# Reordering of the final residual add, output transposes and output stores over more PSUM banks

A Trainium2 kernel in raw Bass, reviewed for correctness before it was run.

## The reference

~~~python
import functools
import jax, jax.numpy as jnp
from jax import lax
import numpy as np
D_MODEL = 1024
BATCH = 1
SEQ = 1024
DEPTH = 1
DEC_BATCH = 8
DEC_SEQ = 1
PAST_LEN = 512
PAGE_SIZE = 128
HEAD_DIM = 64
DIL_GROUPS = ((128, 1), (512, 4), (2048, 16))
HEADS_PER_GROUP = 4
N_ATTN_HEADS = HEADS_PER_GROUP * len(DIL_GROUPS)
ATTN_W = N_ATTN_HEADS * HEAD_DIM
ATTN_OUT_W = HEADS_PER_GROUP * HEAD_DIM
STRIDE_STEPS = 128
CHUNK = 128
SG_GROUPS = 4
SG_GROUP_W = 128
SG_W = SG_GROUPS * SG_GROUP_W
D_FF = -(-8 * D_MODEL // (3 * 256)) * 256
IN_W = 3 * ATTN_W + 2 * SG_W + 2 * D_MODEL
EPS = 1e-6
SCALE = HEAD_DIM ** -0.5
NEG = -1e30
kernel_name = 'gated_dilated_attn_gmlp_decoder_step'
def _rmsnorm(x, g):
    xf = x.astype(jnp.float32)
    y = xf * lax.rsqrt(jnp.mean(xf * xf, axis=-1, keepdims=True) + EPS)
    return (y * g.astype(jnp.float32)).astype(x.dtype)
def _layernorm(x, g, b):
    xf = x.astype(jnp.float32)
    mu = jnp.mean(xf, axis=-1, keepdims=True)
    xc = xf - mu
    y = xc * lax.rsqrt(jnp.mean(xc * xc, axis=-1, keepdims=True) + EPS)
    return (y * g.astype(jnp.float32) + b.astype(jnp.float32)).astype(x.dtype)
def _to_residue(a, dil):
    n, s = a.shape[:2]
    rest = a.shape[2:]
    return a.reshape(n, s // dil, dil, *rest).swapaxes(1, 2).reshape(n * dil, s // dil, *rest)
def _from_residue(a, dil, n):
    m = a.shape[1]
    rest = a.shape[2:]
    return a.reshape(n, dil, m, *rest).swapaxes(1, 2).reshape(n, m * dil, *rest)
def _band_attn(q, k, v):
    n, L, H, hd = q.shape
    blk = STRIDE_STEPS
    nb = -(-L // blk)
    pad = nb * blk - L
    qb = jnp.pad(q, ((0, 0), (0, pad), (0, 0), (0, 0))).reshape(n, nb, blk, H, hd)
    def two_blocks(a):
        ab = jnp.pad(a, ((0, 0), (blk, pad), (0, 0), (0, 0))).reshape(n, nb + 1, blk, H, hd)
        return jnp.concatenate([ab[:, :-1], ab[:, 1:]], axis=2)
    kw, vw = two_blocks(k), two_blocks(v)
    s = jnp.einsum('nbqhd,nbkhd->nbhqk', qb, kw).astype(jnp.float32) * SCALE
    qi = jnp.arange(blk)[:, None]
    ki = jnp.arange(2 * blk)[None, :]
    dist = qi + blk - ki
    kpos = jnp.arange(nb)[:, None, None] * blk - blk + ki[None]
    valid = ((dist >= 0) & (dist <= blk))[None] & (kpos >= 0)
    s = jnp.where(valid[None, :, None], s, NEG)
    lse = jax.nn.logsumexp(s, axis=-1)
    p = jnp.exp(s - lse[..., None])
    o = jnp.einsum('nbhqk,nbkhd->nbqhd', p.astype(v.dtype), vw).reshape(n, nb * blk, H, hd)[:, :L]
    lse = lse.transpose(0, 1, 3, 2).reshape(n, nb * blk, H)[:, :L]
    return o, lse
def _merge_groups(outs, lses):
    o = jnp.stack(outs, 0).astype(jnp.float32)
    w = jax.nn.softmax(jnp.stack(lses, 0), axis=0)
    y = jnp.sum(w[..., None] * o, axis=0)
    return y.reshape(y.shape[0], y.shape[1], ATTN_OUT_W).astype(outs[0].dtype)
def _dilated_prompt(q, k, v):
    n, s = q.shape[:2]
    outs, lses, rows = [], [], []
    for gi, (win, dil) in enumerate(DIL_GROUPS):
        hs = slice(gi * HEADS_PER_GROUP, (gi + 1) * HEADS_PER_GROUP)
        qg, kg, vg = q[:, :, hs], k[:, :, hs], v[:, :, hs]
        o, lse = _band_attn(_to_residue(qg, dil), _to_residue(kg, dil), _to_residue(vg, dil))
        outs.append(_from_residue(o, dil, n))
        lses.append(_from_residue(lse, dil, n))
        keep = min(win, s)
        rows.append(jnp.stack([kg[:, s - keep:], vg[:, s - keep:]], axis=2))
    return _merge_groups(outs, lses), rows
def _dilated_sample(q, k, v, bufs):
    t = q.shape[1]
    outs, lses, rows = [], [], []
    for gi, (win, dil) in enumerate(DIL_GROUPS):
        hs = slice(gi * HEADS_PER_GROUP, (gi + 1) * HEADS_PER_GROUP)
        qg, kg, vg = q[:, :, hs], k[:, :, hs], v[:, :, hs]
        buf = bufs[gi]
        L = buf.shape[1]
        kc = jnp.concatenate([buf[:, :, 0].astype(kg.dtype), kg], axis=1)
        vc = jnp.concatenate([buf[:, :, 1].astype(vg.dtype), vg], axis=1)
        idx = L + jnp.arange(t)[:, None] - jnp.arange(STRIDE_STEPS + 1)[None, :] * dil
        valid = idx >= 0
        idxc = jnp.maximum(idx, 0)
        kgat = jnp.take(kc, idxc, axis=1)
        vgat = jnp.take(vc, idxc, axis=1)
        s = jnp.einsum('nthd,ntkhd->nthk', qg, kgat).astype(jnp.float32) * SCALE
        s = jnp.where(valid[None, :, None, :], s, NEG)
        lse = jax.nn.logsumexp(s, axis=-1)
        p = jnp.exp(s - lse[..., None])
        outs.append(jnp.einsum('nthk,ntkhd->nthd', p.astype(vg.dtype), vgat))
        lses.append(lse)
        rows.append(jnp.stack([kg, vg], axis=2))
    return _merge_groups(outs, lses), rows
def _spatial_mix(vs, w_sg, b_sg):
    n, t, _ = vs.shape
    nc = -(-t // CHUNK)
    pad = nc * CHUNK - t
    vb = jnp.pad(vs, ((0, 0), (0, pad), (0, 0))).reshape(n, nc, CHUNK, SG_GROUPS, SG_GROUP_W)
    w = w_sg * jnp.tril(jnp.ones((CHUNK, CHUNK), w_sg.dtype))
    mixed = jnp.einsum('gts,ncsgd->nctgd', w, vb) + b_sg.T[None, None, :, :, None]
    return mixed.reshape(n, nc * CHUNK, SG_W)[:, :t]
def _layer(x, core, g_mp, g_mq, g_fp, g_fq, w_in, lvg, lvb, w_sg, b_sg, w_pa, w_pb, w_o, w_g, w_u, w_d):
    n, t, _ = x.shape
    h = _rmsnorm(x, g_mp)
    z = h @ w_in
    a = ATTN_W
    splits = [a, 2 * a, 3 * a, 3 * a + SG_W, 3 * a + 2 * SG_W, 3 * a + 2 * SG_W + D_MODEL]
    q, k, v, u, vs, ga, gb = jnp.split(z, splits, axis=-1)
    q = q.reshape(n, t, N_ATTN_HEADS, HEAD_DIM)
    k = k.reshape(n, t, N_ATTN_HEADS, HEAD_DIM)
    v = v.reshape(n, t, N_ATTN_HEADS, HEAD_DIM)
    o_a, rows = core(q, k, v)
    vs = _layernorm(jax.nn.gelu(vs), lvg, lvb)
    o_b = jax.nn.gelu(u) * _spatial_mix(vs, w_sg, b_sg)
    m = jax.nn.sigmoid(ga) * (o_a @ w_pa) + jax.nn.sigmoid(gb) * (o_b @ w_pb)
    x = x + _rmsnorm(m @ w_o, g_mq)
    h = _rmsnorm(x, g_fp)
    f = (jax.nn.silu(h @ w_g) * (h @ w_u)) @ w_d
    x = x + _rmsnorm(f, g_fq)
    return x, rows, vs
def setup_inputs(seed: int = 0) -> dict:
    key = jax.random.key(seed)
    ks = jax.random.split(key, 24)
    f32 = jnp.float32
    def nrm(k, shape, scale):
        return jax.random.normal(k, shape, f32) * scale
    def gain(k, shape):
        return 1.0 + 0.05 * jax.random.normal(k, shape, f32)
    cache_len = [min(w, PAST_LEN) for (w, _) in DIL_GROUPS]
    return {
        'x_prompt': nrm(ks[0], (BATCH, SEQ, D_MODEL), 1.0),
        'x_sample': nrm(ks[1], (DEC_BATCH, DEC_SEQ, D_MODEL), 1.0),
        'cache_win0': nrm(ks[2], (DEPTH, DEC_BATCH, cache_len[0], 2, HEADS_PER_GROUP, HEAD_DIM), 1.0),
        'cache_win1': nrm(ks[3], (DEPTH, DEC_BATCH, cache_len[1], 2, HEADS_PER_GROUP, HEAD_DIM), 1.0),
        'cache_win2': nrm(ks[4], (DEPTH, DEC_BATCH, cache_len[2], 2, HEADS_PER_GROUP, HEAD_DIM), 1.0),
        'g_mix_pre': gain(ks[5], (DEPTH, D_MODEL)),
        'g_mix_post': gain(ks[6], (DEPTH, D_MODEL)),
        'g_ffn_pre': gain(ks[7], (DEPTH, D_MODEL)),
        'g_ffn_post': gain(ks[8], (DEPTH, D_MODEL)),
        'w_in': nrm(ks[9], (DEPTH, D_MODEL, IN_W), D_MODEL ** -0.5),
        'ln_v_g': gain(ks[10], (DEPTH, SG_W)),
        'ln_v_b': nrm(ks[11], (DEPTH, SG_W), 0.02),
        'w_sg': nrm(ks[12], (DEPTH, SG_GROUPS, CHUNK, CHUNK), 0.5 * CHUNK ** -0.5),
        'b_sg': 1.0 + nrm(ks[13], (DEPTH, SG_GROUPS, CHUNK), 0.1),
        'w_proj_attn': nrm(ks[14], (DEPTH, ATTN_OUT_W, D_MODEL), ATTN_OUT_W ** -0.5),
        'w_proj_sg': nrm(ks[15], (DEPTH, SG_W, D_MODEL), SG_W ** -0.5),
        'w_out': nrm(ks[16], (DEPTH, D_MODEL, D_MODEL), D_MODEL ** -0.5),
        'w_gate': nrm(ks[17], (DEPTH, D_MODEL, D_FF), D_MODEL ** -0.5),
        'w_up': nrm(ks[18], (DEPTH, D_MODEL, D_FF), D_MODEL ** -0.5),
        'w_down': nrm(ks[19], (DEPTH, D_FF, D_MODEL), D_FF ** -0.5),
    }
def reference(x_prompt, x_sample, cache_win0, cache_win1, cache_win2, g_mix_pre, g_mix_post, g_ffn_pre, g_ffn_post, w_in, ln_v_g, ln_v_b, w_sg, b_sg, w_proj_attn, w_proj_sg, w_out, w_gate, w_up, w_down):
    yp, ys = x_prompt, x_sample
    rows_p = [[], [], []]
    rows_s = [[], [], []]
    sg_rows = []
    for l in range(DEPTH):
        lw = (g_mix_pre[l], g_mix_post[l], g_ffn_pre[l], g_ffn_post[l], w_in[l], ln_v_g[l], ln_v_b[l],
              w_sg[l], b_sg[l], w_proj_attn[l], w_proj_sg[l], w_out[l], w_gate[l], w_up[l], w_down[l])
        yp, rp, _ = _layer(yp, _dilated_prompt, *lw)
        core_s = functools.partial(_dilated_sample, bufs=(cache_win0[l], cache_win1[l], cache_win2[l]))
        ys, rs, vs_s = _layer(ys, core_s, *lw)
        for gi in range(len(DIL_GROUPS)):
            rows_p[gi].append(rp[gi])
            rows_s[gi].append(rs[gi])
        sg_rows.append(vs_s)
    return (yp, ys,
            jnp.stack(rows_p[0]), jnp.stack(rows_p[1]), jnp.stack(rows_p[2]),
            jnp.stack(rows_s[0]), jnp.stack(rows_s[1]), jnp.stack(rows_s[2]),
            jnp.stack(sg_rows))
_drawn_inputs = setup_inputs
def setup_inputs(seed=0):
    import zlib
    import numpy as np
    out = dict(_drawn_inputs(seed))
    spreads = {}
    factors = {'ln_v_b': 2.759}
    for name, (base, spread) in spreads.items():
        noise = np.random.default_rng([zlib.crc32(name.encode()), seed]).standard_normal(out[name].shape)
        drawn = base * np.exp(spread * noise) if base else spread * noise
        out[name] = __import__('jax').numpy.asarray(drawn.astype(out[name].dtype))
    for name, factor in factors.items():
        out[name] = (out[name] * factor).astype(out[name].dtype)
    return out
~~~

## The kernel before

This version passed the check below.

Parts that the change does not touch are left out, as marked.

~~~python
from contextlib import ExitStack
import concourse.bass as bass
from concourse import mybir
ALU = mybir.AluOpType
ACT = mybir.ActivationFunctionType
F32 = mybir.dt.float32
F32R = mybir.dt.float32r
BF16 = mybir.dt.bfloat16
I32 = mybir.dt.int32
P = 128
D = 1024
KD = D // P
SEQ = 1024
NS = 8
NT = SEQ + NS
TG = NT // 3
HD = 64
SLOTS = 4
GROUPS = 3
AW = 768
SGW = 512
FF = 2816
KF = FF // P
U_COL, V_COL = 3 * AW, 3 * AW + SGW
GA_COL = 3 * AW + 2 * SGW
GB_COL = GA_COL + D
DIL = (1, 4, 16)
CKEYS = (128, 128, 32)
EPS = 1e-6
SCALE = HD ** -0.5
NEG = -1e30
STAGES = [("uv", 8, 8), ("qkv0", 9, 9), ("pb", 4, 8), ("gb0", 4, 4), ("qkv1", 9, 9), ("gb1", 4, 4),
# ... lines 33 to 39 left out
UNITS = _u
FG = 4
ROUNDS = KF // FG
WT = 6
X_TURNS = [(0, 2), (1, 0), (1, 2), (2, 0), (2, 2), (3, 0), (3, 2), (4, 0), (4, 2)]
# ... lines 45 to 63 left out
def build(nc, A, O):
    ctx = ExitStack()
    sem = lambda name: ctx.enter_context(nc.semaphore(name))
    base = (nc.sbuf_base + 31) // 32 * 32
    RB = KD * NT * 4
    R = [base + RB * i for i in range(5)]
    W = base + 5 * RB
    R4 = base + 4 * RB
    X = R4 + RB
    W = nc.sbuf_usable_end // 32 * 32 - 6 * 4096
    XEND = W
# ... lines 75 to 80 left out
    with ctx:
# ... lines 82 to 152 left out
        assert _o <= VTO, (_o, VTO)
        nt_, _o = at("nt_", [P, 3, TG], F32, X)
        sg, _ = at("sg", [P, NT], F32, _o)
        xre = [at(f"xre{i}", [P, D], F32, R[1] + 4096 * i)[0] for i in range(8)]
        xres, _ = at("xres", [P, D], F32, X)
        acc, _o = at("acc", [P, 3, TG], F32, X + 6 * TG * 4)
        diag, _o = at("diag", [P, 3, P], F32, _o)
        sq, _o = at("sq", [P, 2, TG], F32, _o)
        assert _o <= VTO, (_o, VTO)
        diag2, _ = at("diag2", [P, 3, P], F32, VTO)
        r2, _ = at("r2", [P, 3, TG], F32, X + 6 * TG * 4)
        yt, _ = at("yt", [P, 8, D], F32, R4)
        bank = [nc.alloc_psum_tensor(f"bank{i}", [P, 512], F32) for i in range(3)]
        psA = nc.alloc_psum_tensor("psA", [P, 512], F32)
        psB = nc.alloc_psum_tensor("psB", [P, 512], F32)
        psC = nc.alloc_psum_tensor("psC", [P, 512], F32)
        psT = [nc.alloc_psum_tensor(f"psT{i}", [P, 512], F32) for i in range(2)]
        psR = [psA, psB]
        psX = [psT, psR]
        gbank, psO = bank[0:2], bank[2]
        w_in_s = [sem(f"w_landed{i}") for i in range(2)]
        w_hi_s, w_lo_s = sem("w_hi_done"), sem("w_lo_done")
        full = [sem(f"bank_full{i}") for i in range(3)]
        free = [sem(f"bank_free{i}") for i in range(3)]
        dve_s, act_s, pool_s = sem("dve_step"), sem("act_step"), sem("pool_step")
        x_in = [sem(f"x_landed{i}") for i in range(9)]
        gpre_in, small_in, gains_in = sem("g_pre_landed"), sem("small_landed"), sem("gains_landed")
        ident_s, masks_s, gains_t, gains_s = sem("ident_done"), sem("masks_done"), sem("gains_turned"), sem("gains_done")
        x_sq, x_v, x_sd, x_g, x_h, x_t, x_hi, x_lo = [sem("x_" + s) for s in (
            "squared", "var", "sd", "gained", "scaled", "turned", "hi", "lo")]
        uv_s = sem("uv_copied")
        tril_s, ws_t, ws_c = sem("w_sg_masked"), sem("w_sg_turned"), sem("w_sg_copied")
        ln_u, ln_v, ln_t, ln_var, ln_sd, ln_n, ln_mix, ln_o, ln_hi, ln_lo, ln_w, ln_wt = [sem("ln_" + s) for s in (
            "gelu_u", "gelu_v", "turned", "var", "sd", "normalised", "mixed", "gated", "hi", "lo", "weighted", "wturned")]
        sgv_out = sem("sg_v_stored")
        kv_t, kv_d = sem("kv_turned"), sem("kv_stored")
        kv_c = [sem("kv_copied_act"), sem("kv_copied_dve")]
# ... lines 190 to 192 left out
        sk_in = [sem(f"k_cache_landed{i}") for i in range(4)]
        sv_in = sem("v_cache_landed")
        s_qz, s_kt, s_kc, s_sc, s_self, s_sst, s_rows, s_ssr, s_exp, s_pn, s_pt, s_ptc, s_pv, s_oa, s_nt, s_nc, s_out = [
            sem("s_" + s) for s in ("queries", "k_turned", "k_copied", "scores", "self", "scores_out", "rows", "rows_out",
                                    "exp", "probs", "probs_turned", "probs_out", "pv", "o_out", "new_turned", "new_out",
                                    "new_stored")]
        oa_h, oa_s, m_t, m_h, m_l, ga_s = sem("oa_hi"), sem("oa_lo"), sem("m_sum"), sem("m_hi"), sem("m_lo"), sem("ga_tanh")
        xr_in = [sem(f"x_again{i}") for i in range(9)]
        xr_t = sem("x_again_turned")
        xr_c = [sem("x_again_copied_act"), sem("x_again_copied_dve")]
        y1_s, y1_q, y1_a = sem("y1_copied"), sem("y1_squared"), sem("y1_summed")
        n_s, n_v, n_sd, n_d, n_b = [[sem(f"norm{i}_{name}") for i in range(3)] for name in ("sum", "var", "sd", "diag", "spread")]
        r2_s = sem("norm1_copied")
        iota_s, far_s = sem("iota_done"), sem("m_far_started")
        x1_t, x1_s, x1_q, x1_a = sem("x1_term"), sem("x1_done"), sem("x1_squared"), sem("x1_summed")
        f_t, f_h, f_l = sem("f_scaled"), sem("f_hi"), sem("f_lo")
        ff_sg, ff_h, ff_l = sem("ff_silu"), sem("ff_hi"), sem("ff_lo")
        y2_q, y2_a = sem("y2_squared"), sem("y2_sq_summed")
        z_t, z_turn, z_out = sem("z_term"), sem("z_turned"), sem("z_stored")
        z_s = [sem("z_done_dve"), sem("z_done_pool")]
        z_c = [sem("z_copied_act"), sem("z_copied_dve")]
        block = ctx.enter_context(nc.Block())
        tgc = [slice(TG * t, TG * t + TG) for t in range(3)]
        NOFF = (0, P, TG - P)
        TILES_OF = (3, 6, 9)
        def chunks(w, r0, kc, c0, width):
            return w[r0:r0 + kc * P, bass.ds(c0, width)].rearrange("(k p) c -> p k c", p=P)
        @block.sync
        def _(sp):
            w_in = A["w_in"][0]
            def load_w(u, par, src, kc):
                if not isinstance(u, int) or u >= 2:
                    sp.wait_ge(w_lo_s, u - 1)
                sp.dma_start(w_raw[par][:].rearrange("p (k c) -> p k c", k=kc), src).then_inc(w_in_s[par], 16)
            xp = A["x_prompt"][0].rearrange("(t p) d -> t p d", p=P)
            xs = A["x_sample"].rearrange("b s d -> (b s) d")
            for t in range(8):
# ... lines 230 to 254 left out
            def store_kv(pair):
                sp.wait_ge(kv_c[0], 6 * (pair + 1))
                sp.wait_ge(kv_c[1], 5 * (pair + 1))
                for g, name in enumerate(("kv_prompt_g0", "kv_prompt_g1", "kv_prompt_g2")):
                    for kv in range(2):
                        dst = O[name][0, 0, :, kv, 2 * pair:2 * pair + 2, :].rearrange("s h d -> s (h d)")
                        src = vtok if kv else kst
                        for half in ((0, 1) if g == 2 else (1,)):
                            for r in range(4):
# ... lines 264 to 267 left out
                                if g == 0:
                                    sp.dma_start(dst[r:P:4, :], src[96:128, tile, :]).then_inc(kv_d, 16)
                                else:
                                    first = 512 * half if g == 2 else 0
                                    sp.dma_start(dst[first + r:first + 512:4, :], src[:, tile, :]).then_inc(kv_d, 16)
            load_qkv(0)
            for i in range(4):
# ... lines 275 to 289 left out
            def load_k(kk):
# ... lines 291 to 293 left out
                if kk >= 4:
                    sp.wait_ge(s_kt, kk - 3)
                sp.dma_start(kraw[0:ck, kk % 4, :], rows[:, 0, :]).then_inc(sk_in[kk % 4], 16)
                sp.dma_start(cv[0:ck, kk, :], rows[:, 1, :]).then_inc(sv_in, 16)
            for i in range(8):
                u = U0["ga"] + i
# ... lines 300 to 316 left out
            def x_again(t):
                rows, dst = (P, xre[t]) if t < 8 else (NS, xres)
                sp.dma_start(dst[0:rows, :], xp[t] if t < 8 else xs).then_inc(xr_in[t], 16)
            for i in range(8):
                u = U0["wo"] + i
# ... lines 322 to 325 left out
                    for t in range(3 * i - 3, 3 * i):
                        x_again(t)
            wg, wu, wd = A["w_gate"][0], A["w_up"][0], A["w_down"][0]
            with sp.Fori(0, ROUNDS) as i:
                for j in range(FG):
                    u = U0["ffn"] + 12 * i + 2 * j
                    load_w(u, 0, chunks(wg, 0, 8, 512 * i + P * j, P), 8)
                    load_w(u + 1, 1, chunks(wu, 0, 8, 512 * i + P * j, P), 8)
                for j in range(4):
                    u = U0["ffn"] + 12 * i + 8 + j
                    load_w(u, j % 2, wd[bass.ds(512 * i, 512), 256 * j:256 * j + 256].rearrange("(k p) c -> p k c", p=P), 4)
            u = U0["tail"]
            for j in range(2):
                load_w(u + 2 * j, 0, chunks(wg, 0, 8, 512 * ROUNDS + P * j, P), 8)
                load_w(u + 2 * j + 1, 1, chunks(wu, 0, 8, 512 * ROUNDS + P * j, P), 8)
            for j in range(2):
                load_w(u + 4 + j, j, chunks(wd, 512 * ROUNDS, 2, 512 * j, 512), 2)
            yp = O["y_prompt"][0].rearrange("(t p) d -> t p d", p=P)
            for t in range(9):
                sp.wait_ge(z_c[0], t + 1 + min(t + 1, 5))
                if t >= 5:
                    sp.wait_ge(z_c[1], t - 4)
                dst = yp[t] if t < 8 else O["y_sample"].rearrange("b s d -> (b s) d")
                sp.dma_start(dst, yt[0:P if t < 8 else NS, t % 8, :]).then_inc(z_out, 16)
            sp.wait_ge(z_out, 144)
            sp.wait_ge(kv_d, 16 * 64)
            sp.wait_ge(s_out, 48)
            sp.wait_ge(sgv_out, 16)
        @block.tensor
        def _(pe):
            mm = nc.tensor.matmul
            def turn(out, in_):
                k = in_.shape[0]
                return nc.tensor.transpose(out, in_, ident[0:k, 0:k])
            def product3(out, par, ws, hi, lo, k, tg, first, last):
                mm(out[:, 0:TG], w_hi[par][:, ws], hi[:, k, tgc[tg]], start=first, stop=False)
                mm(out[:, 0:TG], w_hi[par][:, ws], lo[:, k, tgc[tg]], start=False, stop=False)
                return mm(out[:, 0:TG], w_lo[par][:, ws], hi[:, k, tgc[tg]], start=False, stop=last)
            def job(m, par, b, tg, kc, width, hi, lo, out=None, wait=True, aside=None):
                if wait:
                    pe.wait_ge(free[tg], m + 1)
                for k in range(kc):
                    if aside and k in aside:
                        aside[k]()
                    ws = slice(width * k + P * b, width * k + P * b + P)
                    ins = product3(out or bank[tg], par, ws, hi, lo, k, tg, k == 0, k == kc - 1)
                return ins.then_inc(full[tg], 1)
            def unit(u, m, par, kc, hi, lo, before=None, after=None):
                pe.wait_ge(w_lo_s, u + 1)
# ... lines 375 to 382 left out
            def pair(U, M, hi, lo, after_pair, before=None, aside={}):
                for n in range(6):
# ... lines 385 to 393 left out
                    else:
                        pe.wait_ge(free[n], M + 1)
                    job(M + j, (U + j) % 2, 0, tg, 8, P, hi, lo, bank[n % 3], wait=False, aside=aside.get(n))
            def after_pair(M):
                return lambda tg: pe.wait_ge(free[(3 + tg) // 2], M + (3 + tg) % 2 + 2)
            pe.sem_inc(at_s, 3)
            pe.sem_inc(at_t1, 2)
# ... lines 401 to 403 left out
            def first_pair(tg):
                for j in range(2):
# ... lines 406 to 409 left out
                    if n >= 3:
                        pe.wait_ge(free[(n - 3) // 2], (n - 3) % 2 + 2)
                    job(j, j, 0, tg, 8, P, h_hi, h_lo, bank[n % 3], wait=False)
            for t in range(9):
                src, rows = (xin[t], P) if t < 8 else (xins, NS)
# ... lines 415 to 423 left out
            pe.wait_ge(gains_in, 48)
            turn(psC[:, 0:24], gpack[:, :]).then_inc(gains_t, 1)
            pe.wait_ge(tril_s, 4)
            for g in range(4):
# ... lines 428 to 490 left out
            def attention(pair, U, M):
                def scores(i, n):
                    r, hh, e = 2 * i + n // 4, n // 2 % 2, n % 2
                    N, T = 16 * pair + 8 * i + n, 8 * pair + 4 * i + n // 2
# ... lines 495 to 521 left out
                def pv(i, n):
                    r, hh, e = 2 * i + n // 4, n // 2 % 2, n % 2
                    N = 16 * pair + 8 * i + n
# ... lines 525 to 537 left out
                def oturn(i, t):
                    T = 8 * pair + 4 * i + t
# ... lines 540 to 692 left out
            def norm_spread(phase, tg):
# ... lines 694 to 696 left out
                if phase != 1 and tg == 2:
                    pe.wait_ge(z_t if phase else x1_t, 8)
                for j in range(3):
                    ins = mm((psT[1] if phase == 1 else psR[tg % 2])[:, NOFF[j]:NOFF[j] + P], ones[:, :],
# ... lines 701 to 728 left out
            M = M0["tail"] + 4
            for n in range(24):
                tg, b = n // 8, n % 8
                if n in (0, 4):
                    pe.wait_ge(w_lo_s, U0["tail"] + 5 + n // 4)
                if b == 0:
                    pe.wait_ge(ff_l, 12 * ROUNDS + 3 + tg + 3)
                if n >= 3:
                    pe.wait_ge(free[(n - 3) // 8], M + (n - 3) % 8 + 2)
                else:
                    pe.wait_ge(free[n], M + 1)
                if n in (12, 20):
                    norm_sum(2, n // 12 - 1 if n == 12 else 1)
                if n == 16:
                    norm_spread(2, 0)
                job(M + b, b // 4, b % 4, tg, 2, 4 * P, a_hi, a_lo, bank[n % 3], wait=False)
            norm_spread(2, 1)
            norm_sum(2, 2)
            norm_spread(2, 2)
            for t in range(9):
                rows = P if t < 8 else NS
                pe.wait_ge(z_s[0], 8 if t < 5 else 16)
                if t >= 2:
                    pe.wait_ge(z_s[1], 8)
                if t:
                    pe.wait_ge(z_c[0], t + min(t, 5))
                if t >= 6:
                    pe.wait_ge(z_c[1], t - 5)
                for k in range(KD):
                    ins = turn(psT[k // 4][0:rows, P * (k % 4):P * (k % 4) + P], xT[:, k, P * t:P * t + rows])
                ins.then_inc(z_turn, 1)
        def by4(ps, n=P):
            return ps[:, :].rearrange("p (k n) -> p k n", k=4)[:, :, 0:n]
        @block.scalar
        def _(act):
            fn = nc.scalar.activation
            act.sem_inc(at_c0, 1)
            act.sem_inc(at_oc, 1)
            def split(u, par, m_used):
                act.wait_ge(w_in_s[par], 16 * (u // 2 + 1) if isinstance(u, int) else u)
                if m_used is not None:
                    act.wait_ge(full[2], m_used)
                fn(w_hi[par][:], w_raw[par][:], ACT.Copy).then_inc(w_hi_s, 1)
            def split_in(u0, per, i, j, m_used):
                u = u0 + j + 2
                par = u % 2
                if isinstance(i, int):
                    u += per * i
                    if u < UNITS:
# ... lines 778 to 780 left out
                act.wait_ge(full[2], m_used)
                fn(w_hi[par][:], w_raw[par][:], ACT.Copy).then_inc(w_hi_s, 1)
            def square(t):
                src, rows = (xin[t], P) if t < 8 else (xins, NS)
                act.wait_ge(x_in[t], 16)
                if t >= 6:
                    act.wait_ge(x_sq, t - 5)
                fn(uv[0:rows, 2 + t % 6, 0:D], src[0:rows, :], ACT.Square, accum_out=stat[0:rows, t:t + 1]).then_inc(x_sq, 1)
            def x_high(t):
                n = P if t < 8 else NS
                act.wait_ge(x_t, t + 1)
                for a in range(2):
                    fn(h_hi[:, 4 * a:4 * a + 4, P * t:P * t + n], by4(psX[t % 2][a], n), ACT.Copy).then_inc(x_hi, 1)
            def first_copies(tg):
                for j in range(2):
                    act.wait_ge(full[tg], j + 1)
                    fn(uv[:, j, tgc[tg]], bank[(2 * tg + j) % 3][:, 0:TG], ACT.Copy).then_inc(free[tg], 1)
            square(0)
            for t in range(9):
# ... lines 800 to 802 left out
                act.wait_ge(x_v, t + 1)
                fn(stat[0:rows, 18 + t:19 + t], stat[0:rows, 9 + t:10 + t], ACT.Sqrt).then_inc(x_sd, 1)
                if t == 0:
                    square(1)
# ... lines 807 to 815 left out
            act.wait_ge(gains_t, 1)
            fn(gains[:, :, :].rearrange("p a k -> p (a k)"), psC[:, 0:24], ACT.Copy).then_inc(gains_s, 1)
            act.wait_ge(ws_t, 1)
            fn(wsT[:, :, :].rearrange("p g t -> p (g t)"), psT[0][:, :], ACT.Copy).then_inc(ws_c, 1)
            first_copies(2)
            split_in(0, 2, 0, 0, 1)
            split_in(0, 2, 0, 1, 2)
            with act.Fori(1, 4) as i:
                for j in range(2):
                    for tg in range(3):
                        act.wait_ge(full[tg], 2 * i + j + 1)
                        fn(uv[:, 2 * i + j, tgc[tg]], bank[tg][:, 0:TG], ACT.Copy).then_inc(free[tg], 1)
                    split_in(0, 2, i, j, 2 * i + j + 1)
            def qkv_copy(pair, j, tg):
# ... lines 830 to 843 left out
            def kv_copy(pair):
                for a in range(0, 11, 2):
                    act.wait_ge(kv_t, 11 * pair + a + 1)
                    n = 1 if a == 6 else 4
                    out = vtok[:, 4 * a:4 * a + n] if a < 7 else kst[:, 4 * (a - 7):4 * (a - 7) + 4]
                    fn(out, by4(psT[0])[:, 0:n], ACT.Copy).then_inc(kv_c[0], 1)
            def gelus(c):
                n = P if c < 8 else NS
# ... lines 852 to 882 left out
            def attention(pair, U, M):
# ... lines 884 to 888 left out
                def copy0(i, n):
                    N = 16 * pair + 8 * i + n
# ... lines 891 to 893 left out
                def ocopy(i, t):
                    T = 8 * pair + 4 * i + t
# ... lines 896 to 941 left out
            for k in range(24):
                act.wait_ge(m_t, k + 1)
                fn(m_hi[:, k // 3, tgc[k % 3]], pt[:, 2 * (k % 2) + 1, :], ACT.Copy).then_inc(m_h, 1)
                if k % 12 == 11:
                    split_in(U0["pa"], 0, 0, k // 12, M0["pa"] + 4 * (k // 12) + 4)
            def x_copy(t):
                n = P if t < 8 else NS
                act.wait_ge(xr_t, t + 1)
                fn(xT[:, 0:4, P * t:P * t + n], by4(psT[0], n), ACT.Copy).then_inc(xr_c[0], 1)
            def y1_copy(j, tg, src):
                act.wait_ge(full[tg], M0["wo"] + j + 1)
                fn(y1[:, j, tgc[tg]], src[:, 0:TG], ACT.Copy).then_inc(free[tg], 1)
            for j in range(WT):
                for tg in range(3):
# ... lines 956 to 962 left out
            def squares(tg, ms):
                for m in ms:
                    k = 8 * tg + m
                    act.wait_ge(x1_s, k + 1)
                    fn(nt_[:, k % 3, :], xT[:, m, tgc[tg]], ACT.Square).then_inc(x1_q, 1)
                    fn(f_hi[:, m, tgc[tg]], xT[:, m, tgc[tg]], ACT.Copy, scale=gains[:, 1, m:m + 1]).then_inc(f_h, 1)
            def y1_pair(n):
                y1_copy(WT + n % 2, n // 2, bank[n % 3])
            def r2_copy(tg):
                act.wait_ge(n_b[1], tg + 1)
                fn(r2[:, tg, :], psT[1][:, 0:TG], ACT.Copy).then_inc(r2_s, 1)
            def silu(m, tg):
                act.wait_ge(free[tg], m + 2)
                fn(sg[:, tgc[tg]], sg[:, tgc[tg]], ACT.Silu).then_inc(ff_sg, 1)
            def a_high(m, j, tg):
                act.wait_ge(free[tg], m + 2)
                fn(a_hi[:, j, tgc[tg]], sq[:, (3 * j + tg) % 2, :], ACT.Copy).then_inc(ff_h, 1)
            for n in range(3):
                y1_pair(n)
# ... lines 982 to 1018 left out
            for j in range(2):
                m = M0["tail"] + 2 * j
                for tg in range(3):
                    silu(m, tg)
                split_in(U0["tail"], 0, 0, 2 * j, m + 1)
                for tg in range(3):
                    a_high(m + 1, j, tg)
                split_in(U0["tail"], 0, 0, 2 * j + 1, m + 2)
            act.wait_ge(ff_l, 3 * KF + 2)
            for k in range(24):
                tg, b = k // 8, k % 8
                act.wait_ge(free[tg], M0["tail"] + 4 + b + 2)
                if k >= 2:
                    act.wait_ge(y2_a, k - 1)
                fn(sq[:, k % 2, :], y2[:, b, tgc[tg]], ACT.Square).then_inc(y2_q, 1)
                if k in (13, 21):
                    root(2, 0 if k == 13 else 1)
            root(2, 2)
            for t in range(9):
                rows = P if t < 8 else NS
                act.wait_ge(z_turn, t + 1)
                if t == 8:
                    act.wait_ge(z_out, 128)
                for a in range(2 if t < 5 else 1):
                    fn(yt[0:rows, t % 8, 512 * a:512 * a + 512], psT[a][0:rows, :], ACT.Copy).then_inc(z_c[0], 1)
        @block.vector
        def _(dve):
            v = nc.vector
            st = Steps(dve, dve_s)
            for tg in range(3):
                dve.sem_inc(free[tg], 1)
            dve.sem_inc(at_m, 1)
            dve.sem_inc(at_c1, 1)
            dve.sem_inc(at_o, 1)
            dve.sem_inc(at_gu, 2)
            def lo_split(u, par):
                dve.wait_ge(w_hi_s, u + 1)
                v.tensor_tensor(w_lo[par][:], w_raw[par][:], w_hi[par][:].bitcast(F32), ALU.subtract).then_inc(w_lo_s, 1)
            def lo_in(u0, per, i, j):
                par = (u0 + j) % 2
                u = u0 + j + 2 + per * i
                if not isinstance(u, int) or u < UNITS:
                    lo_split(u, par)
# ... lines 1062 to 1070 left out
            for t in range(9):
# ... lines 1072 to 1077 left out
                dve.wait_ge(x_g, t + 1)
                v.tensor_scalar(src[0:rows, :], src[0:rows, :], stat[0:rows, 27 + t:28 + t], None, ALU.mult).then_inc(x_h, 1)
                if t:
                    x_low(t - 1)
# ... lines 1082 to 1090 left out
            def kv_copy(pair):
                if pair:
                    dve.wait_ge(kv_d, 16 * 32)
                for a in range(1, 11, 2):
                    dve.wait_ge(kv_t, 11 * pair + a + 1)
                    out = vtok[:, 4 * a:4 * a + 4] if a < 7 else kst[:, 4 * (a - 7):4 * (a - 7) + 4]
                    v.tensor_copy(out, by4(psT[1])).then_inc(kv_c[1], 1)
            dve.wait_ge(small_in, 96)
            for c in range(9):
# ... lines 1100 to 1102 left out
                st.link(v.bn_aggr(stat[0:n, 36:38], stat[0:n, 30:36]))
                v.tensor_scalar(stat[0:n, 39:40], stat[0:n, 37:38], EPS, None, ALU.add).then_inc(ln_var, 1)
                dve.wait_ge(ln_sd, c + 1)
                st.link(v.reciprocal(stat[0:n, 41:42], stat[0:n, 40:41]))
# ... lines 1107 to 1109 left out
                st.link(v.tensor_tensor(vt[0:n, :], vt[0:n, :], lnvg[0:n, :], ALU.mult))
                v.tensor_tensor(vt[0:n, :], vt[0:n, :], lnvb[0:n, :], ALU.add).then_inc(ln_n, 1)
                dve.wait_ge(ln_n, c + 1)
                if c == 8:
# ... lines 1114 to 1123 left out
                else:
                    v.tensor_tensor(mixt[:, :, 0:n], by4(psA, n), uv[:, 0:4, cols], ALU.mult).then_inc(ln_o, 1)
                dve.wait_ge(ln_hi, c + 1)
                v.tensor_tensor(ob_lo[:, :, cols], mixt[:, :, 0:n], ob_hi[:, :, cols].bitcast(F32), ALU.subtract
# ... lines 1128 to 1135 left out
            def attention(pair, U, M):
# ... lines 1137 to 1169 left out
                def gated(i, q):
                    G = 12 * pair + 6 * i + q
# ... lines 1172 to 1176 left out
                def outputs(i, n):
                    N, T = 16 * pair + 8 * i + n, 8 * pair + 4 * i + n // 2
# ... lines 1179 to 1297 left out
            def apply(tg, at_step={}):
                dve.wait_ge(n_b[0], tg + 1)
                for m in range(KD + 2):
# ... lines 1301 to 1308 left out
                    if m >= 2:
# ... lines 1310 to 1313 left out
                        else:
                            dve.wait_ge(x1_a, k)
                            v.tensor_tensor(acc[:, tg, :], acc[:, tg, :], nt_[:, k % 3, :], ALU.add).then_inc(x1_a, 1)
                        dve.wait_ge(f_h, k + 1)
                        v.scalar_tensor_tensor(f_lo[:, n, tgc[tg]], xT[:, n, tgc[tg]], gains[:, 1, n:n + 1],
# ... lines 1319 to 1327 left out
            def y2_add(m, c, tg, src, first=False):
                dve.wait_ge(full[tg], m + 1)
                part = y2[:, c, tgc[tg]]
                if first:
                    v.tensor_copy(part, src[:, 0:TG]).then_inc(free[tg], 1)
                else:
                    v.tensor_tensor(part, part, src[:, 0:TG], ALU.add).then_inc(free[tg], 1)
            head(0, 0)
            tail(0, 0)
# ... lines 1337 to 1372 left out
            for j in range(2):
# ... lines 1374 to 1378 left out
                lo_in(U0["tail"], 0, 0, 2 * j + 1)
            def z_term(tg, m):
                dve.wait_ge(n_b[2], tg + 1)
                part = y2[:, m, tgc[tg]]
                v.scalar_tensor_tensor(part, part, gains[:, 2, m:m + 1], psR[tg % 2][:, 0:TG], ALU.mult, ALU.mult
                                       ).then_inc(z_t, 1)
            def z_add(tg, m):
                dve.wait_ge(z_t, 8 * tg + m + 1)
                part = xT[:, m, tgc[tg]]
                v.tensor_tensor(part, part, y2[:, m, tgc[tg]], ALU.add).then_inc(z_s[0], 1)
            for n in range(24):
                tg, b = n // 8, n % 8
                if n in (13, 21):
                    head(2, n // 8 - 1)
                y2_add(M0["tail"] + 4 + b, b, tg, bank[n % 3])
                if n in (14, 22):
                    tail(2, n // 8 - 1)
                if n >= 16:
                    z_term(0, b)
            for m in range(8):
                z_term(1, m)
            head(2, 2)
            for m in range(8):
                z_add(0, m)
            tail(2, 2)
            for m in range(8):
                z_term(2, m)
                if m:
                    z_add(2, m - 1)
            z_add(2, 7)
            for t in range(5, 9):
                rows = P if t < 8 else NS
                dve.wait_ge(z_turn, t + 1)
                if t == 8:
                    dve.wait_ge(z_out, 128)
                v.tensor_copy(yt[0:rows, t % 8, 512:D], psT[1][0:rows, :]).then_inc(z_c[1], 1)
        @block.gpsimd
        def _(pool):
            g_ = nc.gpsimd
            st = Steps(pool, pool_s)
            pool.sem_inc(ff_l, 2)
            st.link(g_.memset(ident[:], 0.0))
            g_.affine_select(out=ident[:], in_=ident[:], compare_op=ALU.not_equal, fill=1.0, base=0, pattern=[[-1, P]],
                             channel_multiplier=1).then_inc(ident_s, 1)
            pool.wait_ge(gpre_in, 16)
            for t in range(9):
                src, rows = (xin[t], P) if t < 8 else (xins, NS)
                pool.wait_ge(x_sq, t + 1)
                g_.tensor_tensor(src[0:rows, :], src[0:rows, :], g_pre[0:rows, :], ALU.mult).then_inc(x_g, 1)
            pool.wait_ge(small_in, 96)
            for g in range(4):
                g_.affine_select(out=wsg[:, g, :], in_=wsg[:, g, :], compare_op=ALU.is_ge, fill=0.0, base=0,
                                 pattern=[[-1, P]], channel_multiplier=1).then_inc(tril_s, 1)
            def keep(t, base_, pattern, mult):
                return g_.affine_select(out=t, in_=t, compare_op=ALU.is_ge, fill=NEG, base=base_, pattern=pattern,
                                        channel_multiplier=mult)
            g_.iota(iot[:], pattern=[[-1, 256]], base=P, channel_multiplier=1).then_inc(iota_s, 1)
            st.link(g_.memset(ones[:], 1.0))
            st.link(g_.memset(m_main[:], 0.0))
# ... lines 1438 to 1443 left out
            st.link(keep(m_far[:, 0, :], 0, [[1, 256]], -1))
            pool.wait_ge(far_s, 1)
            keep(m_far[:, 1, :], P, [[-1, 256]], 1).then_inc(masks_s, 1)
            def queries(pair):
                def tile(i, t):
                    T = 8 * pair + 4 * i + t
                    pool.wait_ge(at_s, 2 * T + 1)
                    for e in range(2):
                        hd = slice(HD * e, HD * e + HD)
# ... lines 1453 to 1457 left out
            for pair in range(2):
                for tg in range(3):
                    pool.wait_ge(free[tg], M0[f"qkv{pair}"] + 10)
                if pair == 0:
                    pool.wait_ge(ln_lo, 9)
                    for tg in range(3):
                        pool.wait_ge(full[tg], M0["gb0"])
                    st.link(g_.memset(qst[:], 0.0))
                queries(pair)
            pool.wait_ge(kv_d, 16 * 64)
            pool.wait_ge(at_pv, 33)
            st.link(g_.memset(smask[:], 0.0))
            st.link(g_.affine_select(out=smask[:], in_=smask[:], compare_op=ALU.is_ge, fill=NEG, base=0,
# ... lines 1471 to 1473 left out
            for k in range(24):
                pool.wait_ge(m_h, k + 1)
                g_.tensor_tensor(m_lo[:, k // 3, tgc[k % 3]], pt[:, 2 * (k % 2) + 1, :],
                                 m_hi[:, k // 3, tgc[k % 3]].bitcast(F32), ALU.subtract).then_inc(m_l, 1)
            sums = 0
            def y1_square(m, tg):
                nonlocal sums
                pool.wait_ge(free[tg], M0["wo"] + m + 2)
                y = y1[:, m, tgc[tg]]
                if m == 0:
                    g_.tensor_tensor(acc[:, tg, :], y, y, ALU.mult).then_inc(y1_a, 1)
                else:
                    pool.wait_ge(y1_a, sums)
                    st.link(g_.tensor_tensor(sq[:, 0, :], y, y, ALU.mult))
                    g_.tensor_tensor(acc[:, tg, :], acc[:, tg, :], sq[:, 0, :], ALU.add).then_inc(y1_a, 1)
                sums += 1
            def x1_add(tg, ms):
                for m in ms:
                    k = 8 * tg + m
                    pool.wait_ge(x1_t, k + 1)
                    part = xT[:, m, tgc[tg]]
                    g_.tensor_tensor(part, part, nt_[:, k % 3, :], ALU.add).then_inc(x1_s, 1)
            for k in range(3 * WT):
                y1_square(k // 3, k % 3)
            for t in range(2):
                pool.wait_ge(xr_c[t], 9)
            for n in range(3):
                y1_square(WT + n % 2, n // 2)
# ... lines 1502 to 1507 left out
            def a_low(j, tg, g3):
                pool.wait_ge(ff_h, g3 + 1)
                g_.tensor_tensor(a_lo[:, j, tgc[tg]], sq[:, (3 * j + tg) % 2, :], a_hi[:, j, tgc[tg]].bitcast(F32),
                                 ALU.subtract).then_inc(ff_l, 1)
# ... lines 1512 to 1514 left out
                a_low(0, tg, tg)
            for j in range(1, FG):
                for tg in range(3):
                    a_low(j, tg, 3 * j + tg)
            with pool.Fori(1, ROUNDS) as i:
                for j in range(FG):
                    for tg in range(3):
                        a_low(j, tg, 12 * i + 3 * j + tg)
            for j in range(2):
                for tg in range(3):
                    a_low(j, tg, 12 * ROUNDS + 3 * j + tg)
            for k in range(24):
                pool.wait_ge(y2_q, k + 1)
                if k % 8 == 0:
                    g_.tensor_scalar(acc[:, k // 8, :], sq[:, k % 2, :], 1.0, 1.0, ALU.mult, ALU.mult).then_inc(y2_a, 1)
                else:
                    pool.wait_ge(y2_a, k)
                    g_.tensor_tensor(acc[:, k // 8, :], acc[:, k // 8, :], sq[:, k % 2, :], ALU.add).then_inc(y2_a, 1)
            for m in range(8):
                pool.wait_ge(z_t, 8 + m + 1)
                part = xT[:, m, tgc[1]]
                g_.tensor_tensor(part, part, y2[:, m, tgc[1]], ALU.add).then_inc(z_s[1], 1)
_INS = ["x_prompt", "x_sample", "cache_win0", "cache_win1", "cache_win2", "g_mix_pre", "g_mix_post", "g_ffn_pre",
        "g_ffn_post", "w_in", "ln_v_g", "ln_v_b", "w_sg", "b_sg", "w_proj_attn", "w_proj_sg", "w_out", "w_gate",
        "w_up", "w_down"]
_OUTS = [("y_prompt", (1, SEQ, D)), ("y_sample", (NS, 1, D)),
         ("kv_prompt_g0", (1, 1, 128, 2, 4, HD)), ("kv_prompt_g1", (1, 1, 512, 2, 4, HD)),
         ("kv_prompt_g2", (1, 1, 1024, 2, 4, HD)), ("kv_sample_g0", (1, NS, 1, 2, 4, HD)),
         ("kv_sample_g1", (1, NS, 1, 2, 4, HD)), ("kv_sample_g2", (1, NS, 1, 2, 4, HD)),
         ("sg_v_sample", (1, NS, 1, SGW))]
def kernel(**inputs):
    import numpy as _np
    import concourse.bacc as _bacc
    from concourse.bass_utils import run_bass_kernel_spmd as _run
    nc = _bacc.Bacc("TRN2", target_bir_lowering=False, num_devices=1)
    arrays, A, O = {}, {}, {}
    for name in _INS:
        a = _np.ascontiguousarray(inputs[name])
        arrays[f"in_{name}"] = a
        A[name] = nc.dram_tensor(f"in_{name}", a.shape, mybir.dt.from_np(a.dtype), kind="ExternalInput").ap()
    for name, shape in _OUTS:
        O[name] = nc.dram_tensor(f"out_{name}", shape, F32, kind="ExternalOutput").ap()
# ... lines 1557 to 1560 left out
~~~

## The change

The tail of the kernel adds the last residual, turns the result back to row layout and stores nine tiles. The change starts with the tiles that need only the middle third of the tokens, and gives the first third's adds and two of the last third's to GPSIMD. It spreads the transposes over all eight PSUM banks, so that the last four tiles need not wait for copies of one another. The store semaphore is split in two by parity, so that the ninth tile can reuse its staging slot without waiting for every earlier store.

~~~diff
--- before.py
+++ after.py
@@ -167,8 +167,10 @@
         psB = nc.alloc_psum_tensor("psB", [P, 512], F32)
         psC = nc.alloc_psum_tensor("psC", [P, 512], F32)
         psT = [nc.alloc_psum_tensor(f"psT{i}", [P, 512], F32) for i in range(2)]
         psR = [psA, psB]
+        Z_ORDER = (3, 4, 0, 1, 2, 5, 6, 7, 8)
+        psZ = [psT, bank[0:2], psT, bank[0:2], psT, bank[0:2], [bank[2], psB], [psC, psT[0]], [psT[1], psA]]
         psX = [psT, psR]
         gbank, psO = bank[0:2], bank[2]
         w_in_s = [sem(f"w_landed{i}") for i in range(2)]
         w_hi_s, w_lo_s = sem("w_hi_done"), sem("w_lo_done")
@@ -207,9 +209,9 @@
         x1_t, x1_s, x1_q, x1_a = sem("x1_term"), sem("x1_done"), sem("x1_squared"), sem("x1_summed")
         f_t, f_h, f_l = sem("f_scaled"), sem("f_hi"), sem("f_lo")
         ff_sg, ff_h, ff_l = sem("ff_silu"), sem("ff_hi"), sem("ff_lo")
         y2_q, y2_a = sem("y2_squared"), sem("y2_sq_summed")
-        z_t, z_turn, z_out = sem("z_term"), sem("z_turned"), sem("z_stored")
+        z_t, z_turn, z_out = sem("z_term"), sem("z_turned"), [sem("z_stored0"), sem("z_stored1")]
         z_s = [sem("z_done_dve"), sem("z_done_pool")]
         z_c = [sem("z_copied_act"), sem("z_copied_dve")]
         block = ctx.enter_context(nc.Block())
         tgc = [slice(TG * t, TG * t + TG) for t in range(3)]
@@ -340,15 +342,16 @@
                 load_w(u + 2 * j + 1, 1, chunks(wu, 0, 8, 512 * ROUNDS + P * j, P), 8)
             for j in range(2):
                 load_w(u + 4 + j, j, chunks(wd, 512 * ROUNDS, 2, 512 * j, 512), 2)
             yp = O["y_prompt"][0].rearrange("(t p) d -> t p d", p=P)
-            for t in range(9):
-                sp.wait_ge(z_c[0], t + 1 + min(t + 1, 5))
-                if t >= 5:
-                    sp.wait_ge(z_c[1], t - 4)
+            for q, t in enumerate(Z_ORDER):
+                sp.wait_ge(z_c[0], min(2 * q + 2, q + 6))
+                if q >= 5:
+                    sp.wait_ge(z_c[1], q - 4)
                 dst = yp[t] if t < 8 else O["y_sample"].rearrange("b s d -> (b s) d")
-                sp.dma_start(dst, yt[0:P if t < 8 else NS, t % 8, :]).then_inc(z_out, 16)
-            sp.wait_ge(z_out, 144)
+                sp.dma_start(dst, yt[0:P if t < 8 else NS, t % 8, :]).then_inc(z_out[q % 2], 16)
+            sp.wait_ge(z_out[0], 80)
+            sp.wait_ge(z_out[1], 64)
             sp.wait_ge(kv_d, 16 * 64)
             sp.wait_ge(s_out, 48)
             sp.wait_ge(sgv_out, 16)
         @block.tensor
@@ -744,20 +747,30 @@
                 job(M + b, b // 4, b % 4, tg, 2, 4 * P, a_hi, a_lo, bank[n % 3], wait=False)
             norm_spread(2, 1)
             norm_sum(2, 2)
             norm_spread(2, 2)
-            for t in range(9):
+            def z_turn_tile(q, ks=range(KD)):
+                t = Z_ORDER[q]
                 rows = P if t < 8 else NS
-                pe.wait_ge(z_s[0], 8 if t < 5 else 16)
-                if t >= 2:
+                for k in ks:
+                    ins = turn(psZ[q][k // 4][0:rows, P * (k % 4):P * (k % 4) + P], xT[:, k, P * t:P * t + rows])
+                return ins
+            for q in range(5):
+                pe.wait_ge(z_s[0], 8)
+                if q >= 2:
                     pe.wait_ge(z_s[1], 8)
-                if t:
-                    pe.wait_ge(z_c[0], t + min(t, 5))
-                if t >= 6:
-                    pe.wait_ge(z_c[1], t - 5)
-                for k in range(KD):
-                    ins = turn(psT[k // 4][0:rows, P * (k % 4):P * (k % 4) + P], xT[:, k, P * t:P * t + rows])
-                ins.then_inc(z_turn, 1)
+                    pe.wait_ge(z_c[0], 2 * q - 2)
+                z_turn_tile(q).then_inc(z_turn, 1)
+            pe.wait_ge(z_c[0], 10)
+            for k in range(KD):
+                pe.wait_ge(z_s[0], 9 + k if k < 6 else 14)
+                if k >= 6:
+                    pe.wait_ge(z_s[1], 3 + k)
+                for q in range(5, 8):
+                    ins = z_turn_tile(q, [k])
+                    if k == KD - 1:
+                        ins.then_inc(z_turn, 1)
+            z_turn_tile(8).then_inc(z_turn, 1)
         def by4(ps, n=P):
             return ps[:, :].rearrange("p (k n) -> p k n", k=4)[:, :, 0:n]
         @block.scalar
         def _(act):
@@ -1033,15 +1046,15 @@
                 fn(sq[:, k % 2, :], y2[:, b, tgc[tg]], ACT.Square).then_inc(y2_q, 1)
                 if k in (13, 21):
                     root(2, 0 if k == 13 else 1)
             root(2, 2)
-            for t in range(9):
+            for q, t in enumerate(Z_ORDER):
                 rows = P if t < 8 else NS
-                act.wait_ge(z_turn, t + 1)
+                act.wait_ge(z_turn, q + 1)
                 if t == 8:
-                    act.wait_ge(z_out, 128)
-                for a in range(2 if t < 5 else 1):
-                    fn(yt[0:rows, t % 8, 512 * a:512 * a + 512], psT[a][0:rows, :], ACT.Copy).then_inc(z_c[0], 1)
+                    act.wait_ge(z_out[0], 32)
+                for a in range(2 if q < 5 else 1):
+                    fn(yt[0:rows, t % 8, 512 * a:512 * a + 512], psZ[q][a][0:rows, :], ACT.Copy).then_inc(z_c[0], 1)
         @block.vector
         def _(dve):
             v = nc.vector
             st = Steps(dve, dve_s)
@@ -1397,22 +1410,24 @@
                     z_term(0, b)
             for m in range(8):
                 z_term(1, m)
             head(2, 2)
-            for m in range(8):
-                z_add(0, m)
+            for m in range(3):
+                z_add(1, m)
             tail(2, 2)
+            for m in range(3, 8):
+                z_add(1, m)
             for m in range(8):
                 z_term(2, m)
-                if m:
+                if 1 <= m < 7:
                     z_add(2, m - 1)
-            z_add(2, 7)
-            for t in range(5, 9):
+            for q in range(5, 9):
+                t = Z_ORDER[q]
                 rows = P if t < 8 else NS
-                dve.wait_ge(z_turn, t + 1)
+                dve.wait_ge(z_turn, q + 1)
                 if t == 8:
-                    dve.wait_ge(z_out, 128)
-                v.tensor_copy(yt[0:rows, t % 8, 512:D], psT[1][0:rows, :]).then_inc(z_c[1], 1)
+                    dve.wait_ge(z_out[0], 32)
+                v.tensor_copy(yt[0:rows, t % 8, 512:D], psZ[q][1][0:rows, :]).then_inc(z_c[1], 1)
         @block.gpsimd
         def _(pool):
             g_ = nc.gpsimd
             st = Steps(pool, pool_s)
@@ -1529,12 +1544,12 @@
                     g_.tensor_scalar(acc[:, k // 8, :], sq[:, k % 2, :], 1.0, 1.0, ALU.mult, ALU.mult).then_inc(y2_a, 1)
                 else:
                     pool.wait_ge(y2_a, k)
                     g_.tensor_tensor(acc[:, k // 8, :], acc[:, k // 8, :], sq[:, k % 2, :], ALU.add).then_inc(y2_a, 1)
-            for m in range(8):
-                pool.wait_ge(z_t, 8 + m + 1)
-                part = xT[:, m, tgc[1]]
-                g_.tensor_tensor(part, part, y2[:, m, tgc[1]], ALU.add).then_inc(z_s[1], 1)
+            for tg, m in [(0, m) for m in range(8)] + [(2, 6), (2, 7)]:
+                pool.wait_ge(z_t, 8 * tg + m + 1)
+                part = xT[:, m, tgc[tg]]
+                g_.tensor_tensor(part, part, y2[:, m, tgc[tg]], ALU.add).then_inc(z_s[1], 1)
 _INS = ["x_prompt", "x_sample", "cache_win0", "cache_win1", "cache_win2", "g_mix_pre", "g_mix_post", "g_ffn_pre",
         "g_ffn_post", "w_in", "ln_v_g", "ln_v_b", "w_sg", "b_sg", "w_proj_attn", "w_proj_sg", "w_out", "w_gate",
         "w_up", "w_down"]
 _OUTS = [("y_prompt", (1, SEQ, D)), ("y_sample", (NS, 1, D)),
~~~

## The check

The check is the build for the chip, then a run in the instruction-level simulator with its race detector on. The run must end, and the outputs must be finite and agree with the reference within bounds. The ways it can end:

A. it passes
B. a data race: two accesses to the same memory (SBUF, PSUM or DRAM) that nothing orders, a PSUM bank conflict among them
C. a semaphore race: a wait that different increments can meet, or an increment or clear that is not ordered with a wait and can change what the wait sees
D. deadlock or hang: instructions wait on each other for ever, whether the build finds the cycle, the simulator stops, or the run times out
E. NaN or inf turns up in an output or on the way
F. wrong values: finite, but they differ from the reference by more than the check allows
G. a read of memory that was never written or still holds another tile's data, or an access out of bounds
H. the build refuses the kernel: no space, an operand or instruction that the hardware rules do not allow, or a check of the builder such as low-precision accumulation
I. the chip stops the program with an error

## The review, before the run

**The adds.** `tgc[1]` covers columns 344–687, so tiles 3 and 4 (384–639) need only tg 1. VectorE adds tg 1 first, which takes `z_s[0]` to 8, and PE waits for 8 before q=0. Tiles 0, 1 and 2 need tg 0. GPSIMD does those eight adds, and `pe.wait_ge(z_s[1], 8)` guards q≥2.

For tg 2, `if 1 <= m < 7` gives VectorE m=0..5, so `z_s[0]` runs 9..14. GPSIMD does m=6 and 7, so `z_s[1]` runs 9 and 10. PE's `9 + k if k < 6 else 14` and `3 + k` match these. Tile 5 also has tg 1 columns, already complete. Every add waits on `z_t` at `8 * tg + m + 1`, and only VectorE increments `z_t`. Safe.

**PSUM.**
- q=0, 2 and 4 use `psT`; q=1, 3 and 5 use `bank[0:2]`. The wait `2 * q - 2` proves the copies of q-2 are done, since ACT makes two increments per tile there. `pe.wait_ge(z_c[0], 10)` covers all five before the last group.
- The last readers of `bank[0..2]` are the `y2_add` calls. They precede the squares, the sums and `norm_spread(2, 2)`, so PE is ordered behind them.
- `psB` is read by `z_term(1, m)`. `z_s[0] >= 8` implies `z_t >= 16`.
- `psC` has hidden uses. If it holds the norm sum, `norm_spread(2, 2)` follows its reader through head, root and tail.
- `psA` is read by `z_term(2, m)`. GPSIMD's last add waits for `z_t >= 24`, and PE waits for `z_s[1] >= 10` before tile 8.
- q=5..8 occupy eight distinct banks. ACT and VectorE read different halves of the pair. Interleaved transposes do not accumulate, so the shared banks are harmless.

**Copy counts.** `z_turn` rises once per tile in q order. `z_c[0]` after q is `min(2q+2, q+6)`, ending at 14, and `z_c[1]` ends at 4. SP's waits match.

**Progress.** PE's q=0 wait needs VectorE past `tail(2, 2)`, which needs ACT's root and `norm_spread(2, 1)`, which PE issues before any turn. `z_term(2)` needs a spread that PE issues before any turn. No cycle found.

**Reuse of `yt`.** There are eight slots and `t % 8`, so t=8 overwrites slot 0, which the store of t=0 reads. t=0 is q=2, so its store is the second to increment `z_out[0]`. ACT and VectorE guard the overwrite with `wait_ge(z_out[0], 32)`.

The even stores before q=8 are q=0, 2, 4 and 6. SP issues q=4 once `z_c[0]` reaches 10, and q=6 after 12 plus `z_c[1]` at 2. Neither waits for q=2's store to finish. So 32 can come from q=0 plus q=4, or from partial counts of several stores; in the latter case q=2 may still read slot 0.

The Trainium skill's page "DMA: Bandwidth & Descriptors" says that completion is not FIFO per issuing engine, and that two DMAs in flight must not share a semaphore on which a partial count is awaited.

The old wait for 128 was exact: all eight earlier stores, with the ninth impossible before it. The rest of the visible kernel keeps the same discipline. There are nine `x_landed` and nine `x_again` semaphores; `w_landed` is gated by `w_lo_s`, and `k_cache_landed` by `s_kt`. Here an exact wait would be 64, a separate semaphore for q=2, or SP waiting on `z_out[q % 2]` before reusing it.

The final waits of 80 and 64 count all five even and all four odd stores, so they are sound.

**Other.** Shapes for t=8 (8 rows) are unchanged. The values added are the same, so numerics do not change. One more semaphore is no problem. `yt` spans 32768 bytes, inside the 33024-byte region.

The least trusted place is `wait_ge(z_out[0], 32)`. Timing probably lets q=2 finish first, so values should be right. The risk is the detector's view of unordered store completions; it passes only if the detector takes stores of one queue as ordered.

A 32%, B 8%, C 52%, D 2%, E 1%, F 2%, G 1%, H 1%, I 1%.

Forecast: C

## The result

The version failed with a semaphore race.

~~~text
SemaphoreRace: Activation (I-9903) waits for semaphore $247 z_stored0 >= 32, which can be met by SP (I-549) (incremented it to 16), SP (I-553) (incremented it to 32) and also by SP (I-553) (incremented it to 32), SP (I-557) (incremented it to 48): on hardware the wait may pass after either.
~~~

## The repair

A later version passed the same check. Against the failing version:

~~~diff
--- before.py
+++ after.py
@@ -156,18 +156,19 @@
         xre = [at(f"xre{i}", [P, D], F32, R[1] + 4096 * i)[0] for i in range(8)]
         xres, _ = at("xres", [P, D], F32, X)
         acc, _o = at("acc", [P, 3, TG], F32, X + 6 * TG * 4)
         diag, _o = at("diag", [P, 3, P], F32, _o)
         sq, _o = at("sq", [P, 2, TG], F32, _o)
         assert _o <= VTO, (_o, VTO)
         diag2, _ = at("diag2", [P, 3, P], F32, VTO)
         r2, _ = at("r2", [P, 3, TG], F32, X + 6 * TG * 4)
         yt, _ = at("yt", [P, 8, D], F32, R4)
+        yts, _ = at("yts", [NS, D], F32, X)
         bank = [nc.alloc_psum_tensor(f"bank{i}", [P, 512], F32) for i in range(3)]
         psA = nc.alloc_psum_tensor("psA", [P, 512], F32)
         psB = nc.alloc_psum_tensor("psB", [P, 512], F32)
         psC = nc.alloc_psum_tensor("psC", [P, 512], F32)
         psT = [nc.alloc_psum_tensor(f"psT{i}", [P, 512], F32) for i in range(2)]
         psR = [psA, psB]
         Z_ORDER = (3, 4, 0, 1, 2, 5, 6, 7, 8)
         psZ = [psT, bank[0:2], psT, bank[0:2], psT, bank[0:2], [bank[2], psB], [psC, psT[0]], [psT[1], psA]]
         psX = [psT, psR]
@@ -204,19 +205,19 @@
         xr_c = [sem("x_again_copied_act"), sem("x_again_copied_dve")]
         y1_s, y1_q, y1_a = sem("y1_copied"), sem("y1_squared"), sem("y1_summed")
         n_s, n_v, n_sd, n_d, n_b = [[sem(f"norm{i}_{name}") for i in range(3)] for name in ("sum", "var", "sd", "diag", "spread")]
         r2_s = sem("norm1_copied")
         iota_s, far_s = sem("iota_done"), sem("m_far_started")
         x1_t, x1_s, x1_q, x1_a = sem("x1_term"), sem("x1_done"), sem("x1_squared"), sem("x1_summed")
         f_t, f_h, f_l = sem("f_scaled"), sem("f_hi"), sem("f_lo")
         ff_sg, ff_h, ff_l = sem("ff_silu"), sem("ff_hi"), sem("ff_lo")
         y2_q, y2_a = sem("y2_squared"), sem("y2_sq_summed")
-        z_t, z_turn, z_out = sem("z_term"), sem("z_turned"), [sem("z_stored0"), sem("z_stored1")]
+        z_t, z_turn, z_out = sem("z_term"), sem("z_turned"), sem("z_stored")
         z_s = [sem("z_done_dve"), sem("z_done_pool")]
         z_c = [sem("z_copied_act"), sem("z_copied_dve")]
         block = ctx.enter_context(nc.Block())
         tgc = [slice(TG * t, TG * t + TG) for t in range(3)]
         NOFF = (0, P, TG - P)
         TILES_OF = (3, 6, 9)
         def chunks(w, r0, kc, c0, width):
             return w[r0:r0 + kc * P, bass.ds(c0, width)].rearrange("(k p) c -> p k c", p=P)
         @block.sync
@@ -341,22 +342,21 @@
                 load_w(u + 2 * j, 0, chunks(wg, 0, 8, 512 * ROUNDS + P * j, P), 8)
                 load_w(u + 2 * j + 1, 1, chunks(wu, 0, 8, 512 * ROUNDS + P * j, P), 8)
             for j in range(2):
                 load_w(u + 4 + j, j, chunks(wd, 512 * ROUNDS, 2, 512 * j, 512), 2)
             yp = O["y_prompt"][0].rearrange("(t p) d -> t p d", p=P)
             for q, t in enumerate(Z_ORDER):
                 sp.wait_ge(z_c[0], min(2 * q + 2, q + 6))
                 if q >= 5:
                     sp.wait_ge(z_c[1], q - 4)
-                dst = yp[t] if t < 8 else O["y_sample"].rearrange("b s d -> (b s) d")
-                sp.dma_start(dst, yt[0:P if t < 8 else NS, t % 8, :]).then_inc(z_out[q % 2], 16)
-            sp.wait_ge(z_out[0], 80)
-            sp.wait_ge(z_out[1], 64)
+                dst, src = (yp[t], yt[:, t, :]) if t < 8 else (O["y_sample"].rearrange("b s d -> (b s) d"), yts[:])
+                sp.dma_start(dst, src).then_inc(z_out, 16)
+            sp.wait_ge(z_out, 144)
             sp.wait_ge(kv_d, 16 * 64)
             sp.wait_ge(s_out, 48)
             sp.wait_ge(sgv_out, 16)
         @block.tensor
         def _(pe):
             mm = nc.tensor.matmul
             def turn(out, in_):
                 k = in_.shape[0]
                 return nc.tensor.transpose(out, in_, ident[0:k, 0:k])
@@ -1042,24 +1042,22 @@
                 tg, b = k // 8, k % 8
                 act.wait_ge(free[tg], M0["tail"] + 4 + b + 2)
                 if k >= 2:
                     act.wait_ge(y2_a, k - 1)
                 fn(sq[:, k % 2, :], y2[:, b, tgc[tg]], ACT.Square).then_inc(y2_q, 1)
                 if k in (13, 21):
                     root(2, 0 if k == 13 else 1)
             root(2, 2)
             for q, t in enumerate(Z_ORDER):
-                rows = P if t < 8 else NS
+                dst, rows = (yt[:, t, :], P) if t < 8 else (yts[:], NS)
                 act.wait_ge(z_turn, q + 1)
-                if t == 8:
-                    act.wait_ge(z_out[0], 32)
                 for a in range(2 if q < 5 else 1):
-                    fn(yt[0:rows, t % 8, 512 * a:512 * a + 512], psZ[q][a][0:rows, :], ACT.Copy).then_inc(z_c[0], 1)
+                    fn(dst[:, 512 * a:512 * a + 512], psZ[q][a][0:rows, :], ACT.Copy).then_inc(z_c[0], 1)
         @block.vector
         def _(dve):
             v = nc.vector
             st = Steps(dve, dve_s)
             for tg in range(3):
                 dve.sem_inc(free[tg], 1)
             dve.sem_inc(at_m, 1)
             dve.sem_inc(at_c1, 1)
             dve.sem_inc(at_o, 1)
@@ -1416,23 +1414,21 @@
             tail(2, 2)
             for m in range(3, 8):
                 z_add(1, m)
             for m in range(8):
                 z_term(2, m)
                 if 1 <= m < 7:
                     z_add(2, m - 1)
             for q in range(5, 9):
                 t = Z_ORDER[q]
-                rows = P if t < 8 else NS
+                dst, rows = (yt[:, t, :], P) if t < 8 else (yts[:], NS)
                 dve.wait_ge(z_turn, q + 1)
-                if t == 8:
-                    dve.wait_ge(z_out[0], 32)
-                v.tensor_copy(yt[0:rows, t % 8, 512:D], psZ[q][1][0:rows, :]).then_inc(z_c[1], 1)
+                v.tensor_copy(dst[:, 512:D], psZ[q][1][0:rows, :]).then_inc(z_c[1], 1)
         @block.gpsimd
         def _(pool):
             g_ = nc.gpsimd
             st = Steps(pool, pool_s)
             pool.sem_inc(ff_l, 2)
             st.link(g_.memset(ident[:], 0.0))
             g_.affine_select(out=ident[:], in_=ident[:], compare_op=ALU.not_equal, fill=1.0, base=0, pattern=[[-1, P]],
                              channel_multiplier=1).then_inc(ident_s, 1)
             pool.wait_ge(gpre_in, 16)
~~~

## Which parts matter

Each of these was run through the same check:

- only the part of the repair at lines 165 to 165 (from `bank = [nc.alloc_psum_tensor(f"bank{i}", [P, 512], F32) for i in range`) of the failing version: failed with a semaphore race, as before

## Why

The fault is the pair of waits `act.wait_ge(z_out[0], 32)` and `dve.wait_ge(z_out[0], 32)`. They guard the ninth tile's write into slot `t % 8`. The semaphore is shared by every even store, through `.then_inc(z_out[q % 2], 16)`.

**Who uses the slot.** `yt` has eight slots, so t=8 writes slot 0. The earlier user of slot 0 is t=0. In `Z_ORDER = (3, 4, 0, 1, 2, 5, 6, 7, 8)` that is q=2. The wait must therefore prove that the store at q=2 has finished.

**What the count proves.** The stores on `z_out[0]` before the ninth tile are q=0, 2, 4 and 6, worth 16 each. A count of 32 stands for q=0 plus q=2 only if nothing else can have added to the semaphore, or if stores finish in the order of issue.

Neither holds. SP issues q=4 once `z_c[0]` reaches `min(2 * q + 2, q + 6)`, which is 10. ACT has passed 10 copies after q=4 and stands at 13 when it reaches the ninth tile. The store at q=6 needs `z_c[0]` at 12 and `z_c[1]` at 2, so it may be in flight too. In this loop SP waits for no earlier store before it issues a later one.

**The message.** On `z_stored0` the increments to 16, 32 and 48 are the first three in issue order: q=0, 2 and 4. The spacing I-549, I-553, I-557 agrees, because one wait and one store per trip for q<5 put even trips four apart. The checker finds that 32 can be met by q=0 with q=2, and also by q=2 with q=4 while q=0 is outstanding.

The pair it prints leaves q=0 unfinished, which alone would not endanger slot 0. A harmful case, such as partial counts of several stores while q=2 still reads slot 0, follows from the same lack of order but is not the one printed. The message names only Activation. VectorE has the same wait on the same count.

**The repair.** `yts, _ = at("yts", [NS, D], F32, X)` gives the ninth tile its own staging buffer. ACT and VectorE choose it through `dst, rows = (yt[:, t, :], P) if t < 8 else (yts[:], NS)`. SP stores from it through `src`. Slot 0 is then never rewritten, and both waits for 32 are deleted. This cures the fault, because the reuse that needed the wait is gone.

The buffer takes 4096 bytes at X. It fits inside `nt_`, which takes 3·344·4 = 4128 bytes, and so stays below `sg` and `acc`. The repaired version passed.

Going back to one `z_out` with a final wait for 144 = 9·16 is not what removes the race. The split totals of 80 and 64 were also exact. Keeping the split together with `yts` was not run.

**The part run alone.** Adding only the `yts` allocation failed as before. It changes no instruction, so the wait and the reuse remain. It says nothing about the other parts separately.

A smaller repair, not run, is to wait for 64 in both places. That is all four even stores before q=8. The ninth tile's own store waits for `z_c[0]` at 14 and `z_c[1]` at 4, which need the ninth-tile copies of ACT and of VectorE, so it cannot contribute to either wait. The price is waiting for q=4 and q=6 as well.

The evidence does not settle whether q=2's store would really be late in any run.

## On a chip

It could do harm. The Trainium skill's page "DMA: Bandwidth & Descriptors" says that completion is not FIFO per issuing engine and that early engine completions of a later DMA can fill a shared count, so the ninth tile could overwrite rows 0–7 of slot 0 while the store of t=0 still reads them, putting sample values into `y_prompt`. That rests on the skill page and the code; no chip run is shown, and how often it would happen is unknown.

## The review in hindsight

The forecast and the cause were right. The deciding step was to ask which stores can have incremented `z_out[0]` when the wait is reached, and to find that SP issues q=4 and q=6 with no wait on q=2: "So 32 can come from q=0 plus q=4, or from partial counts of several stores". Comparing this with the old wait for 128, exact because it counted every store issued before it, showed what the change had lost.

The review left one question open, whether the detector takes stores of one queue as ordered. The message answers it for this wait: it counts q=2 with q=4 while q=0 is outstanding, so it does not take the increments of these stores as ordered. That printed pair differs from the pair the review named; both come from the same missing order.

The remaining suspicions over banks, copy counts and split adds were closed correctly as far as the passing repair shows, since it keeps them unchanged.

## What to carry to other kernels

When a wait on a DMA semaphore is lowered from the total to a partial count, list every DMA that can have been issued on that semaphore by then. If the value can be reached by different sets of them, the wait is ambiguous, since several DMAs in flight on one semaphore need not complete in order. Splitting a semaphore by parity does not make a partial count safe if the slot's own DMA still shares its half with others in flight. Candidates to check are an exact total, a semaphore per in-flight slot, or a separate buffer that removes the reuse; the repair that passed here uses the last.
